# A change to a kernel

A Trainium2 kernel in Tile. Each change is traced through the code before it is run; then its result is given, and at the end why.

## The inputs

From the reference program:

~~~python
D_MODEL = 1024
BATCH = 1
SEQ = 256
DEPTH = 2
ATT_HEADS = 4
ATT_DIM = 64
ATT_QK = ATT_HEADS * 2 * ATT_DIM
ATT_WIDTH = ATT_HEADS * 2 * ATT_DIM
ROT_DIM = ATT_DIM // 4
ROPE_THETA = 500000.0
Q_BLOCK = 128
GDN_HEADS = 4
GDN_DK = 128
GDN_DV = 128
GDN_WIDTH = GDN_HEADS * GDN_DV
GDN_CONV_CH = 2 * GDN_HEADS * GDN_DK + GDN_WIDTH
CONV_K = 4
GDN_CHUNK = 64
IN_COLS = 2 * ATT_QK + ATT_WIDTH + GDN_CONV_CH + GDN_WIDTH + 2 * GDN_HEADS + 2 * D_MODEL
D_FF = 2816
N_EXPERTS = 8
TOP_K = 2
D_EXPERT = 3584
MOE_BLOCK = 256
NORM_EPS = 1e-6
MAX_POS_OFFSET = 4096
kernel_name = 'hybrid_diffattn_gdn_moe_block'
~~~

The reference program's inputs, by name, type and shape:

~~~text
x: float32 [1, 256, 1024]
positions: int32 [1, 256]
norm_mix_w: float32 [2, 1024]
w_in: float32 [2, 1024, 5640]
q_norm_w: float32 [2, 64]
k_norm_w: float32 [2, 64]
lam_vec: float32 [2, 4, 64]
subln_w: float32 [2, 128]
conv_w: float32 [2, 4, 1536]
a_log: float32 [2, 4]
dt_bias: float32 [2, 4]
gdn_norm_w: float32 [2, 128]
w_branch_a: float32 [2, 512, 1024]
w_branch_b: float32 [2, 512, 1024]
w_out: float32 [2, 1024, 1024]
norm_ffn_w: float32 [2, 1024]
ffn_w_gate_up: float32 [1, 1024, 5632]
ffn_w_down: float32 [1, 2816, 1024]
router_w: float32 [1, 1024, 8]
router_b: float32 [1, 8]
moe_w_gate_up: float32 [1, 8, 1024, 7168]
moe_w_down: float32 [1, 8, 3584, 1024]
~~~

## The kernel

This version passes the check below. Parts that the changes do not touch are left out, as marked.

~~~python
import math
from contextlib import ExitStack
import numpy as np
import concourse.bass as bass
import concourse.bacc as bacc
import concourse.tile as tile
from concourse import mybir
from concourse.bass_utils import run_bass_kernel_spmd
F32 = mybir.dt.float32
F32R = mybir.dt.float32r
I32 = mybir.dt.int32
AF = mybir.ActivationFunctionType
ALU = mybir.AluOpType
AX = mybir.AxisListType
P = 128
S = 256
NB = S // P
# ... lines 18 to 25 left out
UNIT = 2048
# ... lines 27 to 30 left out
N_EXP = 8
D_EXP = 3584
# ... lines 33 to 35 left out
LEVELS = (1, 2, 4, 8, 16)
K_TRI, K_IOTA, K_JLT, K_ROPE, K_TOK, K_KEPT = 0, 256, 384, 448, 456, 460
K_MUP, K_MLO, K_LEV = 0, 256, 512
K_POS = K_KEPT + K_LEV + 128 * len(LEVELS)
K_COLS = K_POS + 3 * N_EXP
# ... lines 41 to 65 left out
class Even:
    def __init__(self, pool, small):
        self.pool, self.small = pool, small
    def tile(self, shape, dtype, past=0, **kw):
        n = math.prod(shape[1:])
        if past:
            return self.pool.tile([shape[0], n + 128], dtype, **kw)[:, past:past + n].rearrange("p (a b) -> p a b", a=shape[1])
        return (self.small if n % 64 else self.pool).tile(shape, dtype, **kw)
def build(ctx, tc, nc, A, out, upto=99):
    whp = hp = None
    PSUM = bass.MemoryType.PSUM
    cp = Even(ctx.enter_context(tc.tile_pool(name="cp", bufs=1)), ctx.enter_context(tc.tile_pool(name="cs", bufs=1)))
    rawp = ctx.enter_context(tc.tile_pool(name="rawp", bufs=NRAW))
    cb = ctx.enter_context(tc.tile_pool(name="cb", bufs=1))
    V, T, G, SC = nc.vector, nc.tensor, nc.gpsimd, nc.scalar
# ... lines 81 to 85 left out
    K = cp.tile([P, K_KEPT], F32, name="K")
# ... lines 87 to 93 left out
        return pp.tile(shape, F32, tag="a", bufs=3, name=name)
    def psb(shape, name):
        return pp.tile(shape, F32, tag="b", bufs=3, name=name)
    def psc(shape, name, which=None):
# ... lines 98 to 100 left out
        return pp.tile(shape, F32, tag=f"c{which}", bufs=1, name=name)
# ... lines 102 to 119 left out
    def write(b, n):
        ns = slice(512 * n, 512 * (n + 1))
        nc.sync.dma_start(out[0, b * P:(b + 1) * P, ns], x[:, b, ns])
    pieces = [1]
    def split(raw_ap, shape, name):
        h = whp.tile(shape, F32R, tag="wh", name=f"wh_{name}")
        lo = whp.tile(shape, F32R, tag="wl", name=f"wl_{name}")
# ... lines 127 to 132 left out
    def block(tag, name, shape=(P, UNIT), dtype=F32):
        return cb.tile(list(shape), dtype, tag=tag, name=name)
    ring, nraw, halves = [None] * NRAW, [0], [2]
    def load(src):
# ... lines 137 to 139 left out
        if tag is None:
            raw = rawp.tile([P, UNIT], F32, tag="raw", name=name)
        else:
            raw = block(tag, name)
# ... lines 144 to 148 left out
    class Parts:
# ... lines 150 to 154 left out
        def __init__(self, pool, l):
            self.pool, self.turns = pool, {}
            self.blocks = {f"c{i}": block(f"c{i}", f"blk{l}{i}") for i in range(8)}
        def tile(self, shape, dtype, name, tag=None, **kw):
            tag = tag or name
            if tag not in self.PLACES:
                return self.pool.tile(shape, dtype, name=name, tag=tag, **kw)
            i = self.turns.get(tag, 0)
            self.turns[tag] = i + 1
            where, o = self.PLACES[tag][i % len(self.PLACES[tag])]
            v = self.blocks[where][0:shape[0], o:o + math.prod(shape[1:])]
            dims = "abcd"[:len(shape) - 1]
            return v.rearrange(f"p ({' '.join(dims)}) -> p {' '.join(dims)}", **dict(zip(dims, shape[1:])))
    def weight_cols(w, u0, nk, name):
        subs = []
        for u in range(nk // 4):
            raw = load(w[u0 + u]).rearrange("p (k n) -> p k n", k=4)
            for s in range(2):
                h, lo = split(raw[:, 2 * s:2 * s + 2, :], [P, 2, 512], f"{name}_{u}_{s}")
                subs.append((4 * u + 2 * s, h, lo))
        return subs
    def weight_rows(w, u, name):
        raw = load(w[u]).rearrange("p (k n) -> p k n", k=2)
        return [split(raw[:, s, :], [P, D], f"{name}_{s}") for s in range(2)]
    class Stream:
        def __init__(self, chunks):
            self.chunks = chunks
            self.units = [(c, u) for c in chunks for u in range(c["nk"] // 4)]
            self.raws, self.subs = [], []
# ... lines 184 to 187 left out
        def split_to(self, n):
            while len(self.subs) < min(n, 2 * len(self.units)):
# ... lines 190 to 192 left out
                raw = self.raws[i // 2][:, 2 * (i % 2):2 * (i % 2) + 2, :]
                self.subs.append(split(raw, [P, 2, 512], f"{c['name']}_{u}_{i % 2}"))
        def run(self, done, now):
            i = 0
            for c in self.chunks:
# ... lines 198 to 201 left out
                if c["held"]:
                    self.split_to(i + nk // 2)
                    for b in range(NB):
                        o = ps[b].rearrange("p a s -> p (a s)")
                        bs = slice(b * P, (b + 1) * P)
                        for k in range(nk):
                            wh, wl = (w[:, k % 2, :] for w in self.subs[i + k // 2])
# ... lines 209 to 213 left out
                for s in range(0 if c["held"] else nk // 2):
                    self.split_to(i + 3)
                    wh, wl = self.subs[i]
                    i += 1
                    for t in range(4):
                        if tok:
# ... lines 220 to 222 left out
                            first, last = k == 0, k == nk - 1
# ... lines 224 to 226 left out
                        else:
                            o = ps[t // 2][:, t % 2, :]
                            q = slice(t * P, (t + 1) * P)
                            for kk in range(2):
                                k = 2 * s + kk
                                first, last = k == 0, k == nk - 1
# ... lines 233 to 240 left out
        live = [[g(done, now), 0.0, None] for g in chains]
# ... lines 242 to 270 left out
    def wstat(subs, act, nt, ps, nk):
        ah, al = act
        for k0, wh, wl in subs:
            for t in range(nt):
                o = ps[t // 2][:, t % 2, :]
                cs_ = slice(t * P, (t + 1) * P)
                for kk in range(2):
                    k = k0 + kk
                    first, last = k == 0, k == nk - 1
# ... lines 280 to 284 left out
        V.tensor_scalar(a, src, scale, eps, op0=ALU.mult, op1=ALU.add)
# ... lines 286 to 291 left out
        G.tensor_tensor(y, a, m.to_broadcast(shape), op=ALU.pow)
        return y
    def norm_scale(pool, tag, bufs):
        ss = pool.tile([P, NB, 2], F32, name="nss")
        for n in range(2):
            ns = slice(512 * n, 512 * (n + 1))
# ... lines 298 to 319 left out
        for kp in range(KD // 2):
# ... lines 321 to 331 left out
        V.tensor_scalar(rc, r, math.sqrt(D), None, op0=ALU.mult)
# ... lines 333 to 369 left out
        c3 = float(np.float32(TWO_PI - c1 - c2))
        MAGIC = 12582912.0
        for i, (off, add) in enumerate(((0.25, math.pi / 2), (0.0, 0.0))):
# ... lines 373 to 384 left out
    def mixer(l, mp):
# ... lines 386 to 409 left out
        def conv(c, dst):
            def evict(ps):
                for i in range(2):
                    acc = mp.tile([P, 2, S], F32, tag="cv", bufs=2, name="cacc")
# ... lines 414 to 444 left out
            on = mp.tile([P, HEADS, P], F32, name="on", **tmp)
# ... lines 446 to 452 left out
        def gdn_pre(done, now):
# ... lines 454 to 482 left out
            eq = mp.tile([P, NB, HEADS], F32, name="eq")
# ... lines 484 to 530 left out
        def solve(b):
            def chain(done, now):
# ... lines 533 to 543 left out
                for i in range(1, len(LEVELS)):
# ... lines 545 to 549 left out
                    X = mp.tile([P, HEADS, P], F32, tag=f"X{b}", name="X")
# ... lines 551 to 559 left out
                X = mp.tile([P, HEADS, P], F32, tag=f"X{b}", name="X")
                pT = psb([P, HEADS, 32], "pT")
                pairs = [(slice(q, q + 32), slice(q + 32, q + 64)) for q in (0, 64)]
                for a, c in pairs:
                    for h in range(HEADS):
                        mm(pX[c, h, :], src[a, h, c], Ti[a, b, h, a], True, True)
                    SC.copy(X[c, :, 0:32], pX[c])
                yield 0.43, 1.3
                for a, c in pairs:
                    for h in range(HEADS):
                        mm(pT[c, h, :], Si[c, b, h, c], X[c, h, 0:32], True, True)
# ... lines 571 to 573 left out
                top, low = slice(0, 64), slice(64, P)
# ... lines 575 to 577 left out
                X = mp.tile([P, HEADS, P], F32, tag=f"X{b}", name="X")
                SC.copy(X[low, :, top], pX[low])
                yield 0.43, 1.3
                pS = psb([P, HEADS, 64], "pS")
                for h in range(HEADS):
                    mm(pS[top, h, :], X[low, h, top], Si[low, b, h, low], True, True)
# ... lines 584 to 587 left out
        def gdn_qk(done, now):
# ... lines 589 to 599 left out
            done["A"] = now[0] + 1.5
        def gdn_post(done, now):
            yield "cv"
            for b in range(NB):
# ... lines 604 to 606 left out
                V.tensor_tensor(vm[:, b, :, :], pv, sk[:, b, :, None].to_broadcast([P, HEADS, P]), op=ALU.mult)
# ... lines 608 to 614 left out
            V.tensor_tensor(vn[:, 0, :, :], U1, beta[:, 0, :, None].to_broadcast([P, HEADS, P]), op=ALU.mult)
# ... lines 616 to 620 left out
            V.tensor_tensor(R, vm[:, 1, :, :], pR, op=ALU.subtract)
            yield 0.85, 1.3
            yield "A"
# ... lines 624 to 632 left out
            V.tensor_tensor(vn[:, 1, :, :], pU2, beta[:, 1, :, None].to_broadcast([P, HEADS, P]), op=ALU.mult)
# ... lines 634 to 644 left out
            for b, turn in enumerate((turn0, turn1)):
                pt_ = turn()
                bs = slice(b * P, (b + 1) * P)
# ... lines 648 to 650 left out
                V.tensor_tensor(obl[:, :, bs], u, obh[:, :, bs], op=ALU.subtract)
# ... lines 652 to 656 left out
        def qk_evict(m):
            def evict(ps):
                rs = mp.tile([P, NB, 8], F32, tag="rs", bufs=2, name="rs")
                for b in range(NB):
# ... lines 661 to 664 left out
                    V.tensor_reduce(rs[:, b, :], sq, axis=AX.X, op=ALU.add)
                rq, _ = rsqrt(mp, rs, [P, NB, 8], 1.0 / 64, EPS, "q")
                for b in range(NB):
                    t = qt[b][:, m, :, :]
                    V.tensor_tensor(t, t, rq[:, b, :, None].to_broadcast([P, 8, 64]), op=ALU.mult)
                    G.tensor_tensor(t, t, qkw[:, l, m, None, :].to_broadcast([P, 8, 64]), op=ALU.mult)
# ... lines 671 to 674 left out
        def attention(done, now):
            yield "ak"
            for b in range(NB):
                q16 = qt[b].rearrange("p m g d -> p (m g) d")
                x1, x2 = q16[:, :, 0:8], q16[:, :, 8:16]
                c_ = cs[:, 0, b, None, :].to_broadcast([P, 16, 8])
                s_ = cs[:, 1, b, None, :].to_broadcast([P, 16, 8])
# ... lines 682 to 687 left out
                V.tensor_tensor(x1, rc, rb_, op=ALU.subtract)
# ... lines 689 to 699 left out
            def scores(h):
                pr_ = mp.tile([P, 2, S + P], F32, tag="pr_", bufs=2, name="pr_")
                st = mp.tile([P, 2, 2, NB], F32, tag="st", bufs=3, name="st")
                for m in range(2):
                    ms = slice(64 * m, 64 * m + 64)
# ... lines 705 to 709 left out
                V.tensor_reduce(st[:, 0, :, 0], pr_[:, :, 0:P], axis=AX.X, op=ALU.max)
                V.tensor_reduce(st[:, 0, :, 1], pr_[:, :, P:P + S], axis=AX.X, op=ALU.max)
                V.tensor_scalar(st[:, 0], st[:, 0], -0.125, None, op0=ALU.mult)
                for m in range(2):
                    for b in range(NB):
                        q = slice(0, P) if b == 0 else slice(P, P + S)
                        SC.activation(pr_[:, m, q], pr_[:, m, q], AF.Exp, bias=st[:, 0, m, b:b + 1], scale=0.125,
                                      accum_out=st[:, 1, m, b:b + 1])
                V.reciprocal(st[:, 1], st[:, 1])
                V.tensor_scalar(st[:, 1, 1, :], st[:, 1, 1, :], nlam[:, l:l + 1], None, op0=ALU.mult)
                for b in range(NB):
                    q = slice(0, P) if b == 0 else slice(P, P + S)
# ... lines 722 to 746 left out
            for b in range(NB):
                for h in range(HEADS):
                    hs = slice(h * P, (h + 1) * P)
# ... lines 750 to 756 left out
            for b in range(NB):
                pt_ = turns[b]()
                bs = slice(b * P, (b + 1) * P)
                SC.activation(oa[:, 0, :, bs], pt_, AF.Copy, scale=subw[:, l:l + 1])
                V.scalar_tensor_tensor(oa[:, 1, :, bs], pt_, subw[:, l:l + 1], oa[:, 0, :, bs], op0=ALU.mult, op1=ALU.subtract)
                yield 0.8, 1.5 * (1 - b)
            done["oa"] = now[0] + 1.6
        def z_evict(ps):
            for i in range(2):
                q = slice(2 * i, 2 * i + 2)
# ... lines 767 to 772 left out
        def gate_evict(g, c):
            def evict(ps):
                tag, bufs = ((("t4", 2), ("kT", 1)), (("t4", 2), ("qT", 1)))[g][c]
                t = sg[g, c] = mp.tile([P, HEADS, S], F32, tag=tag, bufs=bufs, name=f"sg{g}{c}")
                for i in range(2):
                    q = slice(2 * i, 2 * i + 2)
# ... lines 779 to 782 left out
        def yb_evict(c):
            def evict(ps):
                t = sg[1, c]
                for i in range(2):
                    q = slice(2 * i, 2 * i + 2)
                    V.scalar_tensor_tensor(t[:, q, :], t[:, q, :], 1.0, ps[i], op0=ALU.add, op1=ALU.mult)
            return evict
        def ya_evict(c):
            def evict(ps):
# ... lines 792 to 795 left out
                for i in range(2):
                    q = slice(2 * i, 2 * i + 2)
                    q2 = slice(4 * c + 2 * i, 4 * c + 2 * i + 2)
# ... lines 799 to 801 left out
                    V.scalar_tensor_tensor(ml[:, q2, :], ga[:, q, :], 0.5, mh[:, q2, :], op0=ALU.mult, op1=ALU.subtract)
# ... lines 803 to 809 left out
        def chunk(name, w, u0, nk, a, tok, evict, lat, need=None, held=False):
            return dict(name=name, w=w, u0=u0, nk=nk, act=a, tok=tok, evict=evict, lat=lat, need=need, held=held)
        class Late:
            def __init__(self, d, *keys):
                self.d, self.keys = d, keys
# ... lines 815 to 817 left out
        wa, wb, wo = A["w_branch_a"][l], A["w_branch_b"][l], A["w_out"][l]
        stream = Stream([
# ... lines 820 to 828 left out
            chunk("ga1", wi, U_GA + 2, KD, act, False, gate_evict(0, 1), 2.0, "A"),
            chunk("gb1", wi, U_GB + 2, KD, act, False, gate_evict(1, 1), 2.0, "A"),
# ... lines 831 to 835 left out
            chunk("wo1", wo, 2, KD, Late(mg, "h", "l"), True, out_evict(1), 0.0, held=True),
        ])
        stream.load_to(3)
        M = mp.tile([P, K_POS - K_KEPT], F32, name="M")
        if l == 0:
            late_constants()
        nc.sync.dma_start(M, A["consts"][:, K_KEPT:K_POS])
# ... lines 843 to 846 left out
    def ffn(l, fp):
        wg, wd = A["ffn_w_gate_up"], A["ffn_w_down"]
# ... lines 849 to 858 left out
        def down(c, ah, al):
            w2 = weight_rows(wd, c, f"fd{c}")
            steps = [(s, n, b) for s in range(2) for n in range(2) for b in range(NB)]
            if 2 * c + 1 == nff - 1:
                steps.sort(key=lambda t: t[1:])
            for s, n, b in steps:
                wh, wl = w2[s]
                first, last = c + s == 0, 2 * c + s == nff - 1
                bs, ns = slice(b * P, (b + 1) * P), slice(512 * n, 512 * (n + 1))
                mm(po[b][n], ah[:, s, bs], wh[:, ns], first, False)
                mm(po[b][n], ah[:, s, bs], wl[:, ns], False, False)
                mm(po[b][n], al[:, s, bs], wh[:, ns], False, last)
        pend = None
        for c in range(nff // 2):
            pg, pu = [bank(f"pf{i}") for i in range(2)]
            wstat(weight_cols(wg, 2 * c, KD, f"fg{c}"), act, 4, [pg, pu], KD)
            gt = fp.tile([P, 2, S], F32, tag="gt", bufs=2, name="gt")
            up = fp.tile([P, 2, S], F32, tag="up", bufs=2, name="up")
            V.tensor_tensor(gt, pg, rB, op=ALU.mult)
            SC.activation(gt, gt, AF.Silu)
            V.tensor_tensor(up, pu, rB, op=ALU.mult)
            V.tensor_tensor(gt, gt, up, op=ALU.mult)
            ah = fp.tile([P, 2, S], F32R, tag="ah", bufs=3, name="ah")
            al = fp.tile([P, 2, S], F32R, tag="al", bufs=3, name="al")
            SC.copy(ah, gt)
            V.tensor_tensor(al, gt, ah, op=ALU.subtract)
# ... lines 885 to 888 left out
        with tc.high_priority():
            for n in range(2):
                for b in range(NB):
                    xs = x[:, b, 512 * n:512 * (n + 1)]
                    V.tensor_tensor(xs, xs, po[b][n], op=ALU.add)
    def moe(l, ep, wp, dram, over):
        NS, E = P, N_EXP
        nch = D_EXP // 512
# ... lines 897 to 911 stand in the diff
                        pin(SC.copy(h, raw))
                    self.raws.append(raw)
                    self.his.append(h)
            def lo(self, n):
                while len(self.los) < min(n, len(self.srcs)):
                    i = len(self.los)
                    self.hi(i + 1)
                    raw, h = self.raws[i], self.his[i]
                    if i % 3 == 0:
# ... lines 921 to 927 stand in the diff
                self.lo(i + 3)
                return self.his[i], self.los[i]
        who = ep.tile([P, E], I32, name="who")
        number = [0] + [None] * (E - 1)
        def source(name, q, u):
            if number[q] is None:
                number[q] = nc.values_load(who[0:1, q:q + 1], engines=[mybir.EngineType.SP], min_val=0, max_val=E - 1)
            return A[name][number[q], u]
        def sources(order):
            srcs, prev = [], []
            for q, c in order:
                srcs += [("moe_w_gate_up", q, u + i) for u in (2 * c, 14 + 2 * c) for i in range(2)] + prev
                prev = [("moe_w_down", q, 2 * c + i) for i in range(2)]
            return srcs + prev
        def both(many, little, start, end):
            at = {start + round(i * (end - start) / (len(little) - 1)): v for i, v in enumerate(little)}
            many = iter(many)
            return [at[v] if v in at else next(many) for v in range(len(at) + E * nch - len(little))]
        one = lambda q: [(q, c) for c in range(nch)]
        mixed = both(*(sum([one(q) for q in range(E) if few(q) == f], []) for f in (False, True)), 3, E * nch - 3)
        begin = {q: mixed.index((q, 0)) for q in range(E)}
        end = {q: mixed.index((q, nch - 1)) for q in range(E)}
        def plan():
# ... lines 951 to 954 left out
            for q in sorted(range(1, E), key=lambda q: begin[q]):
                first = 1 if prev[q] is None else end[prev[q]] if few(q) else begin[prev[q]] + 1
                for turn in range(begin[q] - 1, first - 1, -1):
                    get = max(turn - 2, 1)
                    if turn > get and not taken & set(range(get, turn)):
                        break
                else:
                    raise AssertionError(q)
                taken |= set(range(get, turn))
                todo.setdefault(turn, []).insert(0, ("turn", q))
# ... lines 965 to 972 stand in the diff
            V.tensor_scalar(wn, wn, math.sqrt(D), None, op0=ALU.mult)
            rw = ep.tile([P, KD, E], F32, name="rw")
# ... lines 975 to 993 stand in the diff
            slot = ep.tile([P, NB, E], F32, name="slot")
            def scores(b, n):
                ns = slice(512 * n, 512 * (n + 1))
                ps = psb([P, 4, P], "pnt")
                for i in range(4):
                    T.transpose(ps[:, i, :], x[:, b, (4 * n + i) * P:(4 * n + i + 1) * P], ident)
                SC.copy(hT[:, 4 * n:4 * n + 4, b * P:(b + 1) * P], ps)
                sq = ep.tile([P, 512], F32, tag="eah", bufs=1, name="nsq")
                SC.activation(sq, x[:, b, ns], AF.Square, accum_out=ss[:, b, n:n + 1])
                for k in range(4 * n, 4 * n + 4):
                    mm(pl[b], hT[:, k, b * P:(b + 1) * P], rw[:, k, :], k == 0, k == KD - 1)
            def choose(b):
                c = slice(b, b + 1)
                V.scalar_tensor_tensor(a[:, c], ss[:, b, 0:1], D * EPS, ss[:, b, 1:2], op0=ALU.add, op1=ALU.add)
                G.tensor_tensor(r[:, c], a[:, c], mhalf, op=ALU.pow)
                V.scalar_tensor_tensor(lg[:, b, :], pl[b], r[:, c], rb, op0=ALU.mult, op1=ALU.add)
                lj, le = lg[:, b, None, :].to_broadcast([P, E, E]), lg[:, b, :, None].to_broadcast([P, E, E])
                V.tensor_tensor(eq[:, b], lj, le, op=ALU.is_equal)
                V.tensor_tensor(gt[:, b], lj, le, op=ALU.is_gt)
                V.tensor_tensor(eq[:, b], eq[:, b], jlt, op=ALU.mult)
                V.tensor_tensor(gt[:, b], gt[:, b], eq[:, b], op=ALU.add)
                V.tensor_reduce(rank[:, b, :], gt[:, b], axis=AX.X, op=ALU.add)
# ... lines 1016 to 1021 left out
                V.tensor_tensor(slot[:, b, :], sel[:, b, :], pc, op=ALU.mult)
                for n in range(2):
                    ns = slice(512 * n, 512 * (n + 1))
                    SC.activation(xs[b][:, ns], xs[b][:, ns], AF.Copy, scale=r[:, c])
            def weigh(b, n):
                ns = slice(512 * n, 512 * (n + 1))
                (G, V)[n].tensor_tensor(xs[b][:, ns], x[:, b, ns], wn[:, ns], op=ALU.mult)
            for b in range(NB):
                scores(b, 0)
                weigh(b, 0)
            for b in range(NB):
                scores(b, 1)
                weigh(b, 1)
# ... lines 1035 to 1042 stand in the diff
            G.tensor_copy(iota2[:, HALF * i:HALF * (i + 1)], iota[:, 0:HALF])
        G.tensor_tensor(halves2, ident[:, 0:HALF], ident[:, HALF:P], op=ALU.add)
        held = ep.tile([P, NB, E, 3], F32, name="held")
        xd = dram.tile([S, D], F32, name="xd")
# ... lines 1047 to 1097 stand in the diff
                sl = ep.tile([P, NB, E], F32, name="slot2")
                for b in range(NB):
                    V.tensor_tensor(sl[:, b, :], slotp[:, b, :], kp[:, 8:16], op=ALU.subtract)
                xt = [ep.tile([P, D], F32, tag=("xs0", "hTf")[b], name=f"xt{b}") for b in range(NB)]
                for b in range(NB):
                    nc.sync.dma_start(xt[b], xd[b * P:(b + 1) * P, :])
            order = [v for q in range(E) for v in one(q)] if off else mixed
            ws = Weights(sources(order), "o") if off else W
            used = [0]
            def places(e, GM):
                ph = psb([P, 3], "pheld")
                for b in range(NB):
                    mm(ph, GM[:, b], held[:, b, e, :], b == 0, b == NB - 1)
# ... lines 1111 to 1114 left out
                empty = K[:, K_TOK + 2:K_TOK + 3]
                V.tensor_tensor(rows[:, 1:2], rows[:, 1:2], empty, op=ALU.mult)
                V.tensor_tensor(rows[:, 0:1], rows[:, 0:1], rows[:, 1:2], op=ALU.subtract)
                V.tensor_tensor(ri[:, 1:2], rows[:, 0:1], empty, op=ALU.add)
                return ri, rows
            def gather(e):
                GM = ep.tile([P, NB, NS], F32, tag="GM", bufs=1, name="GM")
                early, half = not off and e == 0, not off and few(e)
                for b in range(NB):
                    place = slot0[:, b, :] if early else sl[:, b, e:e + 1]
                    V.tensor_tensor(GM[:, b], iota0 if early else iota2 if half else iota, place.to_broadcast([P, NS]), op=ALU.is_equal)
                xg = rows = None
                if not off and e:
# ... lines 1128 to 1130 left out
                    G.indirect_dma_start(out=xg[0:n, :], out_offset=None, in_=xd[:, :],
                                         in_offset=bass.IndirectOffsetOnAxis(ap=rows[0][0:n, 0:1], axis=0))
                def turn():
                    n = HALF if half else P
                    hs = ep.tile([P, KD, 2, n], F32R, tag="hTf" if half else "hTe", bufs=1 if half else 2, name="hTe")
                    for kq in range(0, KD, 4):
# ... lines 1137 to 1144 left out
                        pin(SC.copy(hs[:, kq:kq + 4, 0, :], pg_))
                        pin(V.tensor_tensor(hs[:, kq:kq + 4, 1, :], pg_, hs[:, kq:kq + 4, 0, :], op=ALU.subtract))
                    return hs, GM, rows
                return turn
            def unit(k):
                used[0] += 1
                return [w.rearrange("p (k n) -> p k n", k=k) for w in ws.take(used[0] - 1)]
            def mp(o, lhsT, rhs, start, stop):
                pin(T.matmul(o, lhsT, rhs, start=start, stop=stop))
            def products(o, parts, wh, wl, first, last):
                if len(parts) == 1:
                    mp(o, parts[0], wh, first, False)
                    mp(o, parts[0], wl, False, last)
                else:
                    mp(o, parts[0], wh, first, False)
                    mp(o, parts[0], wl, False, False)
                    mp(o, parts[1], wh, False, last)
            def gu(hTe, half, name):
                ps = psa([P, 512], f"p{name}")
                for u in range(2):
                    wh, wl = unit(4)
                    for kk in range(4):
                        k = 4 * u + kk
                        parts = [hTe[:, k].rearrange("p a s -> p (a s)")] if half else [hTe[:, k, 0, :], hTe[:, k, 1, :]]
# ... lines 1169 to 1184 stand in the diff
                for n in range(2):
                    pin(SC.activation(ys[:, 512 * n:512 * (n + 1)], py[n], AF.Copy, scale=w[:, 2:3]))
                n = HALF if half else P
                for r in range(0, P, n):
                    G.indirect_dma_start(out=acc[:, :], out_offset=bass.IndirectOffsetOnAxis(ap=ri[0:n, 1:2], axis=0),
                                         in_=ys[r:r + n, :], in_offset=None, compute_op=ALU.add)
            def turned_one_hot(GMe):
                pgt = psb([P, S], "pgt")
                for b in range(NB):
                    pin(T.transpose(pgt[:, b * P:(b + 1) * P], GMe[:, b, :], ident))
                GT = over.tile([P, S], F32R, tag="GT", bufs=1, name="GT")
                pin(V.tensor_copy(GT, pgt))
                return GT
# ... lines 1198 to 1205 stand in the diff
                        pso = psb([P, 512], "pso")
                        mm(pso, GT[:, b * P:(b + 1) * P], yh, True, False)
                        mm(pso, GT[:, b * P:(b + 1) * P], yl, False, True)
                        V.scalar_tensor_tensor(x[:, b, ns], pso, gate[:, b, e:e + 1], x[:, b, ns],
                                               op0=ALU.mult, op1=ALU.add)
                        if e == E - 1:
# ... lines 1212 to 1223 stand in the diff
                down(e, c, act, st["py"])
                if c == nch - 1:
                    if st["rows"]:
                        add_rows(st["rows"], st["half"], st["py"])
                    else:
                        scatter(e, st["GT"], st["py"])
                    if not off and e == E - 2:
                        for b in range(NB):
                            nc.gpsimd.dma_start(x[:, b, :], acc[b * P:(b + 1) * P, :])
            states, turns = {}, {}
            for v, (e, c) in enumerate(order):
                if c == 0:
                    hTe, GMe, rows = have.pop(e)
                    half = not off and few(e)
                    if off or e == E - 1:
# ... lines 1239 to 1244 stand in the diff
                while later:
                    later.pop()()
                g = ep.tile([P, 512], F32, tag="egt", bufs=1, name="egt")
                pin(SC.activation(g, pg_, AF.Copy if st["half"] else AF.Silu))
                pu_ = gu(st["hTe"], st["half"], f"u{e}")
                if st["half"]:
                    up = ep.tile([P, 512], F32, tag="eup", bufs=1, name="eup")
                    pin(SC.copy(up, pu_))
                else:
                    pin(V.tensor_tensor(g, pu_, g, op=ALU.mult))
                for what, q in ([("get", e + 1)] if c == 1 else [("turn", e + 1)] if c == 4 else []) if off else todo.get(v, []):
# ... lines 1256 to 1261 left out
                if st["half"]:
                    pt_ = psb([P, 2, 4, HALF], "pef")
                    for i, r in enumerate((g, up)):
                        for t in range(4):
                            pin(T.matmul(pt_[:, i, t, :], r[:, t * P:(t + 1) * P], halves2, start=i + t == 0, stop=i + t == 4))
                    sg = ep.tile([P, 4, HALF], F32, tag="eup", bufs=1, name="esg")
                    pin(SC.activation(sg, pt_[:, 0], AF.Silu))
                    pin(V.tensor_tensor(sg, pt_[:, 1], sg, op=ALU.mult))
                    a2 = ep.tile([P, 4, 2, HALF], F32R, tag="ea2", bufs=1, name="ea2")
                    def parts(a2=a2, sg=sg):
                        pin(SC.copy(a2[:, :, 0, :], sg))
                        pin(V.tensor_tensor(a2[:, :, 1, :], sg, a2[:, :, 0, :], op=ALU.subtract))
                    later.append(parts)
                    act = [a2.rearrange("p t a s -> p t (a s)")]
                else:
                    pt_ = psb([P, 4, NS], "pet")
                    for t in range(4):
                        pin(T.transpose(pt_[:, t, :], g[:, t * P:(t + 1) * P], ident))
                    act = [ep.tile([P, 4, NS], F32R, tag=t, bufs=1, name=t) for t in ("eah", "eal")]
                    pin(SC.copy(act[0], pt_))
                    pin(V.tensor_tensor(act[1], pt_, act[0], op=ALU.subtract))
                if c == 0:
                    if st["half"]:
                        st["py"] = [psa([P, 512], "pya"), psb([P, 512], "pyb")]
                    else:
                        st["py"] = [psc([P, 512], f"py{n}", n) for n in range(2)]
                pend.append((st, e, c, act))
                if c == (0 if off else nch - 2) and (off or e == E - 1):
# ... lines 1290 to 1292 left out
        most = nc.values_load(cint[0:1, 0:1], min_val=0, max_val=S)
        with tc.If(most > NS):
            experts(NS)
    with ExitStack() as early:
        hp = Even(early.enter_context(tc.tile_pool(name="hp", bufs=1)), None)
        whp = early.enter_context(tc.tile_pool(name="whp", bufs=4))
# ... lines 1299 to 1302 left out
        if upto >= 1:
            with tc.tile_pool(name="mp0", bufs=1) as mp, tc.tile_pool(name="ms0", bufs=1) as ms:
                pieces[0] = 2
                mixer(0, Parts(beside(mp, ms), 0))
        if upto >= 2:
            with tc.tile_pool(name="fp0", bufs=1) as fp, tc.tile_pool(name="fs0", bufs=1) as fs:
                pieces[0] = 1
                ffn(0, Even(fp, fs))
        if upto >= 3:
            with tc.tile_pool(name="mp1", bufs=1) as mp, tc.tile_pool(name="ms1", bufs=1) as ms:
                pieces[0] = 2
                mixer(1, Parts(beside(mp, ms), 1))
    if upto >= 4:
        with tc.tile_pool(name="wp", bufs=1) as wp, tc.tile_pool(name="over", bufs=1) as over, tc.tile_pool(name="ep", bufs=1) as ep, \
                tc.tile_pool(name="es", bufs=1) as es, \
                tc.tile_pool(name="dram", bufs=1, space=bass.MemoryType.DRAM) as dram:
            ring[:] = ["c3", "c1", "c2", "c0", "c4", "c5", "c6"] + [None] * NRAW
            nraw[0] = 0
            over.tile([P, 128], F32, name="over")
            moe(1, Even(ep, es), wp, dram, over)
# ... lines 1323 to 1326 left out
def program(arrays, upto=99):
    nc = bacc.Bacc("TRN2", target_bir_lowering=False, num_devices=1)
    A = {k: nc.dram_tensor(k, a.shape, mybir.dt.from_np(a.dtype), kind="ExternalInput").ap() for k, a in arrays.items()}
    out = nc.dram_tensor("out", (1, S, D), F32, kind="ExternalOutput").ap()
    with tile.TileContext(nc, schedule_with_timeline_sim=True) as tc, ExitStack() as ctx:
        build(ctx, tc, nc, A, out, upto)
    return nc
def host_arrays(inputs):
    f = {k: np.asarray(v) for k, v in inputs.items()}
    def col_units(w):
        k, n = w.shape
        t = w.reshape(k // 512, 4, P, n // 512, 512).transpose(3, 0, 2, 1, 4)
        return t.reshape(-1, P, UNIT)
    def row_units(w):
        return w.reshape(-1, 2, P, D).transpose(0, 2, 1, 3).reshape(-1, P, UNIT)
    def small(w):
        return w.reshape(KD, P, 8).transpose(1, 0, 2).reshape(P, KD * 8)
    def stack(ws):
        return np.ascontiguousarray(np.stack(ws))
    a = {"x": np.ascontiguousarray(f["x"]), "consts": shape_constants(), "ident": np.eye(P, dtype=np.float32)}
    w_in = f["w_in"]
    a["w_in"] = stack([col_units(np.concatenate([w[:, :C_BETA], w[:, C_GA:]], axis=1)) for w in w_in])
# ... lines 1349 to 1369 left out
~~~

## The check

Each version is built for the chip and then run in the instruction-level simulator with its race detector on. The run must end, and the outputs must be finite and agree with the reference within bounds. A version can fail by a data race, a semaphore race, a deadlock, NaN or inf, wrong values, a read of memory that it has not written, or a refusal by the build. The simulator fills memory that was never written with NaN and refuses most reads of bytes that still belong to an earlier tile. Tile gives a tile its slot at its first write; tiles of one tag take their slots in the order in which the code first writes them, while other ready work may be reordered; a deadlock over slots is found when the kernel is built.

## Change 1, to the kernel above

~~~diff
--- before.py
+++ after.py
@@ -897,15 +897,15 @@
         def pin(ins):
             return tc.keep_in_program_order(ins)
         class Weights:
-            def __init__(self, srcs, name):
-                self.srcs, self.name = srcs, name
+            def __init__(self, srcs, name, ahead=False):
+                self.srcs, self.name, self.ahead = srcs, name, ahead
                 self.raws, self.his, self.los = [], [], []
-            def hi(self, n, first=None):
+            def hi(self, n):
                 while len(self.his) < min(n, len(self.srcs)):
                     i = len(self.his)
                     raw = load(source(*self.srcs[i]))
-                    if first:
-                        h = block(first, f"wh_{self.name}{i}", dtype=F32R)
+                    if self.ahead and i == 0:
+                        h = block("c6", f"wh_{self.name}{i}", dtype=F32R)
                         SC.copy(h, raw)
                     else:
                         h = wp.tile([P, UNIT], F32R, tag="wh", bufs=4, name=f"wh_{self.name}{i}")
@@ -921,7 +921,9 @@
                         w = block("c7", f"wl_{self.name}{i}", dtype=F32R)
                     else:
                         w = wp.tile([P, UNIT], F32R, tag="wl", bufs=2, name=f"wl_{self.name}{i}")
-                    pin(V.tensor_tensor(w, raw, h, op=ALU.subtract))
+                    ins = V.tensor_tensor(w, raw, h, op=ALU.subtract)
+                    if i or not self.ahead:
+                        pin(ins)
                     self.los.append(w)
             def take(self, i):
                 self.hi(i + 4)
@@ -965,8 +967,8 @@
                 todo.setdefault(get, []).append(("get", q))
             return todo
         todo = plan()
-        W = Weights(sources(mixed), "e")
-        W.hi(1, "c6")
+        W = Weights(sources(mixed), "e", True)
+        W.lo(1)
         with tc.high_priority():
             wn = ep.tile([P, D], F32, tag="hTe", bufs=2, name="wn")
             nc.scalar.dma_start(wn, A["norm_moe"].partition_broadcast(P))
@@ -975,19 +977,21 @@
             nc.scalar.dma_start(rw, A["router_w"].rearrange("p (k n) -> p k n", k=KD))
             wc = cols[:, V_FFN + 8 * l:V_FFN + 8 * l + 8]
             V.scalar_tensor_tensor(rw, rw, math.sqrt(D), wc[:, :, None].to_broadcast([P, KD, E]), op0=ALU.mult, op1=ALU.mult)
+            kp = ep.tile([P, 3 * E], F32, name="kp")
+            nc.scalar.dma_start(kp, A["consts"][:, K_POS:K_COLS])
             hT = ep.tile([P, KD, S], F32, tag="hTe", bufs=2, name="hTr")
             xs = [ep.tile([P, D], F32, tag=("xs0", "hTf")[b], name=f"xs{b}") for b in range(NB)]
             pl = [psc([P, E], f"pl{b}", b) for b in range(NB)]
             ss = ep.tile([P, NB, 2], F32, name="nss")
             a = ep.tile([P, NB], F32, name="nra")
             r = ep.tile([P, NB], F32, name="nr")
-            work = wp.tile([P, UNIT], F32, tag="wl", bufs=2, name="work")
+            work = ep.tile([P, 512], F32, tag="eup", name="work")
             gt, eq = (work[:, i * NB * E * E:(i + 1) * NB * E * E].rearrange("p (b e j) -> p b e j", b=NB, e=E) for i in range(2))
             rank, lg, ex = (work[:, 2 * NB * E * E + i * NB * E:2 * NB * E * E + (i + 1) * NB * E].rearrange("p (b e) -> p b e", b=NB)
                             for i in range(3))
             sel = ep.tile([P, NB, E], F32, name="sel")
             slot0 = ep.tile([P, NB, 1], F32, name="slot0")
-            iota0 = ep.tile([P, P], F32, tag="eup", name="iota0")
+            iota0 = work[:, 384:512]
             iota = K[:, K_IOTA:K_IOTA + P]
             G.tensor_copy(iota0, iota)
             jlt = K[:, K_JLT:K_JLT + 64].rearrange("p (e j) -> p e j", e=E)
@@ -1035,8 +1039,6 @@
                 choose(b)
         gate = ep.tile([P, NB, E], F32, name="gate")
         slotp = ep.tile([P, NB, E], F32, name="slotp")
-        kp = ep.tile([P, 3 * E], F32, name="kp")
-        nc.scalar.dma_start(kp, A["consts"][:, K_POS:K_COLS])
         iota2 = ep.tile([P, P], F32, name="iota2")
         halves2 = ep.tile([P, HALF], F32, name="halves2")
         for i in range(2):
@@ -1047,51 +1049,49 @@
         acc = dram.tile([S + P, D], F32, name="acc")
         for b in range(NB):
             nc.scalar.dma_start(xd[b * P:(b + 1) * P, :], xs[b])
-            nc.scalar.dma_start(acc[b * P:(b + 1) * P, :], x[:, b, :])
-        nc.scalar.dma_start(acc[S:S + P, :], x[:, 0, :])
         cint = ep.tile([P, 1], I32, name="cint")
         def gates():
             pcn = psb([P, E], "pcn")
             for b in range(NB):
                 mm(pcn, ones, sel[:, b, :], b == 0, b == NB - 1)
             cnt = ep.tile([P, 2, E], F32, name="cnt")
-            V.tensor_copy(cnt[:, 0], pcn)
-            V.tensor_copy(cnt[:, 1], cnt[:, 0])
-            V.tensor_scalar(cnt[:, 1, 0:1], cnt[:, 0, 0:1], float(S + 1), None, op0=ALU.add)
+            pin(V.tensor_copy(cnt[:, 0], pcn))
+            pin(V.tensor_copy(cnt[:, 1], cnt[:, 0]))
+            pin(V.tensor_scalar(cnt[:, 1, 0:1], cnt[:, 0, 0:1], float(S + 1), None, op0=ALU.add))
             cj, ce = cnt[:, 1, None, :].to_broadcast([P, E, E]), cnt[:, 1, :, None].to_broadcast([P, E, E])
-            V.tensor_tensor(eq[:, 0], cj, ce, op=ALU.is_equal)
-            V.tensor_tensor(gt[:, 0], cj, ce, op=ALU.is_gt)
-            V.tensor_tensor(eq[:, 0], eq[:, 0], jlt, op=ALU.mult)
-            V.tensor_tensor(gt[:, 0], gt[:, 0], eq[:, 0], op=ALU.add)
-            V.tensor_reduce(cnt[:, 1], gt[:, 0], axis=AX.X, op=ALU.add)
+            pin(V.tensor_tensor(eq[:, 0], cj, ce, op=ALU.is_equal))
+            pin(V.tensor_tensor(gt[:, 0], cj, ce, op=ALU.is_gt))
+            pin(V.tensor_tensor(eq[:, 0], eq[:, 0], jlt, op=ALU.mult))
+            pin(V.tensor_tensor(gt[:, 0], gt[:, 0], eq[:, 0], op=ALU.add))
+            pin(V.tensor_reduce(cnt[:, 1], gt[:, 0], axis=AX.X, op=ALU.add))
             at = ep.tile([P, E, E], F32, name="at")
             ranks, most_, numbers = (kp[:, 8 * i:8 * i + 8] for i in range(3))
-            V.tensor_tensor(at, cnt[:, 1, None, :].to_broadcast([P, E, E]), ranks[:, :, None].to_broadcast([P, E, E]), op=ALU.is_equal)
+            pin(V.tensor_tensor(at, cnt[:, 1, None, :].to_broadcast([P, E, E]), ranks[:, :, None].to_broadcast([P, E, E]), op=ALU.is_equal))
             def placed(out, v):
-                V.tensor_tensor(gt[:, 0], at, v[:, None, :].to_broadcast([P, E, E]), op=ALU.mult)
-                V.tensor_reduce(out, gt[:, 0], axis=AX.X, op=ALU.add)
-            placed(cnt[:, 1], numbers)
-            V.tensor_copy(who, cnt[:, 1])
-            placed(cnt[:, 1], cnt[:, 0])
-            V.tensor_tensor(cnt[:, 1], cnt[:, 1], most_, op=ALU.subtract)
+                n = v.shape[1]
+                pin(V.tensor_tensor(gt[:, 0:n], at[:, None].to_broadcast([P, n, E, E]), v[:, :, None, :].to_broadcast([P, n, E, E]), op=ALU.mult))
+                pin(V.tensor_reduce(out, gt[:, 0:n], axis=AX.X, op=ALU.add))
+            placed(cnt[:, 1:2], numbers[:, None])
+            pin(V.tensor_copy(who, cnt[:, 1]))
+            placed(cnt[:, 1:2], cnt[:, 0:1])
+            pin(V.tensor_tensor(cnt[:, 1], cnt[:, 1], most_, op=ALU.subtract))
             cmax = ep.tile([P, 1], F32, name="cmax")
-            V.tensor_reduce(cmax, cnt[:, 1], axis=AX.X, op=ALU.max)
-            V.tensor_scalar(cmax, cmax, float(P), None, op0=ALU.add)
-            V.tensor_copy(cint, cmax)
+            pin(V.tensor_reduce(cmax, cnt[:, 1], axis=AX.X, op=ALU.max))
+            pin(V.tensor_scalar(cmax, cmax, float(P), None, op0=ALU.add))
+            pin(V.tensor_copy(cint, cmax))
             mx = ep.tile([P, NB], F32, name="mx")
-            V.tensor_reduce(mx, lg, axis=AX.X, op=ALU.max)
-            V.tensor_tensor(ex, lg, mx[:, :, None].to_broadcast([P, NB, E]), op=ALU.subtract)
-            SC.activation(ex, ex, AF.Exp)
-            V.scalar_tensor_tensor(ex, slot, 0.0, ex, op0=ALU.is_gt, op1=ALU.mult)
-            V.tensor_reduce(mx, ex, axis=AX.X, op=ALU.add)
-            V.reciprocal(mx, mx)
-            V.tensor_tensor(ex, ex, mx[:, :, None].to_broadcast([P, NB, E]), op=ALU.mult)
-            for b in range(NB):
-                placed(gate[:, b, :], ex[:, b, :])
-                placed(slotp[:, b, :], slot[:, b, :])
-            V.tensor_copy(held[:, :, :, 0], K[:, K_TOK:K_TOK + 2, None].to_broadcast([P, NB, E]))
-            V.memset(held[:, :, :, 1], 1.0)
-            V.tensor_copy(held[:, :, :, 2], gate)
+            pin(V.tensor_reduce(mx, lg, axis=AX.X, op=ALU.max))
+            pin(V.tensor_tensor(ex, lg, mx[:, :, None].to_broadcast([P, NB, E]), op=ALU.subtract))
+            pin(SC.activation(ex, ex, AF.Exp))
+            pin(V.scalar_tensor_tensor(ex, slot, 0.0, ex, op0=ALU.is_gt, op1=ALU.mult))
+            pin(V.tensor_reduce(mx, ex, axis=AX.X, op=ALU.add))
+            pin(V.reciprocal(mx, mx))
+            pin(V.tensor_tensor(ex, ex, mx[:, :, None].to_broadcast([P, NB, E]), op=ALU.mult))
+            placed(gate, ex)
+            placed(slotp, slot)
+            pin(V.tensor_copy(held[:, :, :, 0], K[:, K_TOK:K_TOK + 2, None].to_broadcast([P, NB, E])))
+            pin(V.memset(held[:, :, :, 1], 1.0))
+            pin(V.tensor_copy(held[:, :, :, 2], gate))
         def experts(off):
             sl, xt = slotp, xs
             if off:
@@ -1169,16 +1169,17 @@
                         products(ps, parts, wh[:, kk, :], wl[:, kk, :], k == 0, k == KD - 1)
                 return ps
             def down(e, c, act, py):
-                for t2 in range(0, 4, 2):
-                    f0 = 4 * c + t2
-                    order = [(s, n) for s in range(2) for n in range(2)]
-                    if e == E - 1 and f0 + 2 == D_EXP // P:
-                        order.sort(key=lambda t: t[1])
-                    wh, wl = unit(2)
-                    for s, n in order:
-                        first, last = f0 + s == 0, f0 + s == D_EXP // P - 1
-                        ns = slice(512 * n, 512 * (n + 1))
-                        products(py[n], [a[:, t2 + s, :] for a in act], wh[:, s, ns], wl[:, s, ns], first, last)
+                steps = [(i, r, n) for i in range(2) for r in range(2) for n in range(2)]
+                if e == E - 1 and c == nch - 1:
+                    steps.sort(key=lambda t: t[2])
+                ws2 = {}
+                for i, r, n in steps:
+                    if i not in ws2:
+                        ws2[i] = unit(2)
+                    wh, wl = ws2[i]
+                    f = 4 * c + 2 * i + r
+                    ns = slice(512 * n, 512 * (n + 1))
+                    products(py[n], [a[:, 2 * i + r, :] for a in act], wh[:, r, ns], wl[:, r, ns], f == 0, f == D_EXP // P - 1)
             def add_rows(rows, half, py):
                 ri, w = rows
                 ys = ep.tile([P, D], F32, name="ys")
@@ -1198,8 +1199,8 @@
             def scatter(e, GT, py):
                 for n in range(2):
                     ns = slice(512 * n, 512 * (n + 1))
-                    yh = ep.tile([P, 512], F32R, tag="eah", bufs=1, name="yh")
-                    yl = ep.tile([P, 512], F32R, tag="eal", bufs=1, name="yl")
+                    yh = ep.tile([P, 512], F32R, tag=("egt", "eah")[n], name="yh")
+                    yl = ep.tile([P, 512], F32R, tag=("eup", "eal")[n], name="yl")
                     SC.copy(yh, py[n])
                     V.tensor_tensor(yl, py[n], yh, op=ALU.subtract)
                     for b in range(NB):
@@ -1212,12 +1213,14 @@
                             write(b, n)
             with tc.high_priority():
                 have = gather(0)
-            ws.hi(2)
-            ws.lo(1)
+            ws.hi(1 if off else 4)
+            ws.lo(1 if off else 2)
             with tc.high_priority():
                 have = {0: have()}
             if not off:
-                gates()
+                for b in range(NB):
+                    pin(nc.scalar.dma_start(acc[b * P:(b + 1) * P, :], x[:, b, :]))
+                pin(nc.scalar.dma_start(acc[S:S + P, :], x[:, 0, :]))
             pend, later = [], []
             def finish():
                 st, e, c, act = pend.pop()
@@ -1239,6 +1242,8 @@
                         rows = None
                     states[e] = dict(hTe=hTe, GM=GMe, rows=rows, half=half)
                 st = states[e]
+                if not off and v == 1:
+                    gates()
                 if not off and v == 1:
                     st["rows"] = places(e, st["GM"])
                 pg_ = gu(st["hTe"], st["half"], f"g{e}")
~~~

### Trace

1. The diff, hunk by hunk.
 - `Weights`: an `ahead` flag. Unit 0's high part goes in block "c6", and its low part is computed unpinned.
 - `W.hi(1, "c6")` becomes `W.lo(1)`, so the "c7" low part is also formed before routing.
 - The `kp` load moves earlier. `work` moves from `wp` tag "wl" to `ep` tag "eup", `[P, 512]`, and `iota0` becomes columns 384:512 of it.
 - The old `kp` lines go.
 - The `acc` DMAs leave this place. `gates()` pins its instructions, and `placed` takes a leading dimension.
 - `down` issues by `(i, r, n)` steps with units fetched lazily.
 - `scatter`: `yh`, `yl` take tags "egt", "eup" for n=0 and "eah", "eal" for n=1.
 - Start-up uses `hi(4)` and `lo(2)` in the main pass. `acc` is filled by pinned DMAs on the scalar queue.
 - `gates()` runs at `v == 1`.

2. Weights: does `source` read `who` before it is written? `gates()` now comes after turn 0. Sources 0..3 are expert 0's turn 0, 4..7 turn 1's gate/up, 8..9 turn 0's down. `hi(4)` reaches index 3. Turn 0 calls `take(0)` to `take(3)`, the last with `hi(7)`, index 6. `both(..., 3, ...)` puts the first small expert at turn 3, whose sources start at 16, and turn 1 is already treated as expert 0 by `places(e, st["GM"])`. `number = [0] + ...` makes expert 0 static, so no `values_load` precedes `gates()`.

3. Blocks: raw loads 0..6 follow the ring c3, c1, c2, c0, c4, c5, c6. Raw 6 needs "c6", held by high part 0, whose last matmuls belong to `take(0)`. Raw 6 is asked for at `take(3)`, later in the code, so its wait points backwards. Low parts 0 and 3 share "c7": index 3 arrives at `take(1)`, after the products of `take(0)`. "wh" has 4 buffers, and indices 1..4 fill them; index 5 comes at `take(2)`, after index 1's products in `take(1)`. These waits all point backwards.

4. `work`: columns 0:128 are `gt`, 128:256 `eq`, 256:304 `rank`, `lg`, `ex`, and 384:512 `iota0`; 304 < 384, so nothing overlaps. Does anyone take "eup" before `gates()` has finished with `work`? Other users are `up` and `esg` of half experts (turn 3 at the earliest) and `yl` in `scatter`. Expert 0 has `rows` from turn 1, so it goes to `add_rows`. Turns 0 to 2 use no "eup" tile. `gather(0)` reads `iota0` before. The tag was already 2048 bytes because of `up`, so it does not grow.

5. `placed`: for `gate`, `v` is `ex`, `[P, 2, 8]`, n = 2. `gt[:, 0:2]` is `[P, 2, 8, 8]`, `at[:, None]` broadcasts to that, and reduction gives `[P, 2, 8]`. For `cnt[:, 0:1]`, n = 1. `numbers[:, None]` is `[P, 1, 8]`. `kp` is loaded by the DMA before any of these reads. Shapes match.

6. `acc` is filled in program order before any indirect add, and the add names the same DRAM tile, whose dependencies Tile tracks. It reads `x` before the last expert alters it. Nothing opens here.

7. `down`: at a last expert's final chunk the sort by n visits (0,0),(0,1),(1,0),(1,1) for n=0, then again for n=1. `unit(2)` is called once for i=0 and once for i=1, in order. `f == 0` starts and `f == 27` stops each `py[n]`. The later unit's `take` may need a buffer of unit 0's: with four "wh" slots plus two "wl" and "c7", the fetch `hi(i + 4)` for i=1 reaches four past it. Could that need a unit still used by n=1? At the final chunk no sources remain (`min(n, len(self.srcs))`), so nothing further is fetched.

8. `scatter`: is tag "egt" free when `yh` for n=0 is written? The loop writes `g = ep.tile([P, 512], F32, tag="egt", bufs=1, ...)` after the first `gu`, and outside the half path its last readers are `T.transpose(pt_[:, t, :], g[...], ident)`, into `pt_ = psb([P, 4, NS], "pet")`. The calls of `finish()` fall in left-out lines. The printed lines fix the place closely: `pend.append` closes the turn and `finish` pops one entry; the half path defers `parts`, run by `later.pop()()` after the next turn's first `gu`, and `down` needs that operand. So the pop for a previous chunk follows `while later`; from there to `pt_` the only omitted lines are 1256 to 1261, after `g` is written and before it is transposed.

9. Main pass: expert E-1 is the one that scatters, and mixed order ends with the large experts because the small ones stop at `E * nch - 3`. If E-1 is large, its final chunk is the last turn, so its `finish` follows the loop with no `g` open. That pass closes.

10. Second pass, `experts(NS)`, built under `tc.If` whatever the count: `off` is nonzero, `order` runs each expert's seven chunks in turn, `rows = None`. Expert 0's chunk 6 is pended at v=6 and finished at v=7, that is at expert 1, chunk 0. By then `g` of v=7 holds the sole "egt" slot. `scatter(0, ...)` first writes `yh` by `SC.copy(yh, py[n])`, which needs that slot, so it waits for the transposes of `g` at v=7.

11. Can those transposes go ahead of the scatter? They write `pet`, tag "b". The scatter's `pso = psb([P, 512], "pso")` is tag "b" too, four tiles, written earlier in the code. Tiles of one tag are first written in code order, so `pet` waits for `pso`. The first `pso` is written by `mm(pso, GT[...], yh, ...)`, which needs `yh`. Chain: `yh` waits for release of `g`, `g` for `pet`, `pet` for `pso`, `pso` for `yh`. Three PSUM buffers do not help, because the order of first writes is fixed.

12. Did the old tags have this? "eah" and "eal" are held by the previous chunk's `act`, freed by `down` just before the scatter, and the new turn's `act` is allocated after. No cycle there; the new one comes from the "egt" tag. "eup" has no holder in this pass, so only "egt" matters.

13. Forecast: the start-up and routing moves close. The cycle on "egt" and tag "b" occurs in the overflow pass at v=7 on any schedule, and slot allocation meets it while building. The one reservation is that `finish()`'s line is not printed, though its place is confined by the deferred `parts`. Deadlock is the expected first failure.

Verdict before the run: it deadlocks (chance of passing: 12 in 100).

### Result

The version deadlocked.

~~~text
DeadlockException: Deadlock detected!
Tile GM_15225 (needed by I-15226, InstTensorTensor from kernel.py::1125) is waiting for a slot of tag 'GM' (without tag= or offset=, a tile's tag is its name) of pool 'ep' (bufs=1); all of that tag's slots are held by GM_14314.
Tile yh_15108 (needed by I-15110, InstTensorCopy from kernel.py::1204) is waiting for a slot of tag 'egt' of pool 'ep' (bufs=1); all of that tag's slots are held by egt_15032.
Tile raw397_15368 (needed by I-15369, InstDMACopy from kernel.py::146) is waiting for a slot of tag 'c3' of pool 'cb' (bufs=1); all of that tag's slots are held by raw385_15090.
If the tiles on a line above must be live at the same time, raise bufs= for their tag or give some of them another tag.
  line 1372, in kernel: nc = program(arrays)
  line 1336, in program: with tile.TileContext(nc, schedule_with_timeline_sim=True) as tc, ExitStack() as ctx:
~~~

## Trying a fix

Steps 10 and 11 found this: yh_15108 is that scatter's first `yh`, egt_15032 the open turn's `g`. GM_15225 and raw397_15368 are later requests queued behind it. One repair is a second `yh` place unheld in this pass; "ea2", written only by half experts, supplies it.

~~~diff
--- before.py
+++ after.py
@@ -1200,5 +1200,5 @@
                 for n in range(2):
                     ns = slice(512 * n, 512 * (n + 1))
-                    yh = ep.tile([P, 512], F32R, tag=("egt", "eah")[n], name="yh")
+                    yh = ep.tile([P, 512], F32R, tag=("ea2", "eah")[n], name="yh")
                     yl = ep.tile([P, 512], F32R, tag=("eup", "eal")[n], name="yl")
                     SC.copy(yh, py[n])
~~~

With "ea2", `yh` no longer waits for `g`, so `pso` can precede `pet`. `a2` holds 4 * 2 * 64 elements, 2048 bytes per partition, exactly `yh`'s size, so the pool does not grow. In the main pass the last half expert's `a2` is consumed before the final scatter. The remaining risk is a later fault in the moved routing or the pinned `acc` fills that the deadlock hid. Chance of passing: 83 in 100.

The patched version passed the check.

The pass confirms that moving `yh` for n=0 off "egt" frees the build. It cures the fault without added order: both halves keep separate tags, and nothing of the change is given up. That `a2` is consumed before the main pass's final scatter rests on `few` and on the call of `finish()`, which are both left out. No other hunk was tested alone, and the patched version was not run on a chip.

## Why change 1 failed

The rule that decides the case is the check's: tiles of one tag are first written in code order. A later turn's "pet" therefore cannot pass the scatter's "pso", and a holder whose last reader writes "pet" cannot be released for the scatter's operand. The message does not list "pet" or "pso"; that link is read from the rule and the printed `psb` calls.

Before the change `yh` and `yl` took "eah" and "eal", held by the finished chunk's `act`, whose last readers in `down` come just before.

On a chip. The build stops while the instructions are being ordered, so no program exists and nothing reaches a chip.

The trace in hindsight. Steps 8, 10 and 11 decided it. The message confirms the `yh` and `g` half.

Step 7's "the fetch `hi(i + 4)` for i=1 reaches four past it" holds only if "it" is unit 0. `hi(n)` stops at a length of n, so `take(i)` reaches index i + 3, which is three past the unit taken and four past the unit before it. The conclusion stands, as nothing remains to fetch there.

Step 8 rested on left-out lines for the call of `finish()`; the order in `sources`, gate and up before the previous chunk's down, supports it. Step 9 rested on `few`, also left out. The patched version keeps the other hunks unchanged, and together they pass the check.

To carry over. When a temporary is moved to another tag, find which tiles hold that tag's slots at each call site, delayed calls included, and check whether the last reader of the holder it must wait for has itself to wait for the new tile or its consumers, as it does here through a shared PSUM tag.
